# A change to a kernel

A Trainium2 kernel in Tile. Each change is traced through the code before it is run; then its result is given, and at the end why.

## The inputs

From the reference program:

~~~python
D_MODEL = 1024
BATCH = 1
SEQ = 512
DEPTH = 2
HEAD_DIM = 64
A_HEADS = 8
B_HEADS = 8
A_WIDTH = A_HEADS * HEAD_DIM
B_WIDTH = B_HEADS * HEAD_DIM
DECAY_LORA = 64
ICLR_LORA = 64
GATE_LORA = 160
A_COLS = 3 * A_WIDTH + DECAY_LORA + ICLR_LORA + GATE_LORA
B_COLS = 3 * B_WIDTH
EVEN_COLS = A_COLS + B_COLS
SB_BLOCK = 128
GN_EPS = 64e-5
LRU_WIDTH = 1280
LRU_BLOCKS = 10
LRU_BLOCK_DIM = LRU_WIDTH // LRU_BLOCKS
CONV_WIDTH = 4
LRU_C = 8.0
N_GROUPS = 4
EXPERTS_PER_GROUP = 4
N_EXPERTS = N_GROUPS * EXPERTS_PER_GROUP
EXPERT_TOPK = 2
D_EXPERT = 512
RMS_EPS = 1e-6
N_EVEN = (DEPTH + 1) // 2
N_ODD = DEPTH // 2
kernel_name = 'hybrid_rwkv7_stickbreak_rglru_hmoe'
~~~

The reference program's inputs, by name, type and shape:

~~~text
x: float32 [1, 512, 1024]
norm_mix: float32 [2, 1024]
norm_ffn: float32 [2, 1024]
w_in_even: float32 [1, 1024, 3360]
mu_a: float32 [1, 1824]
w0: float32 [1, 512]
decay_up: float32 [1, 64, 512]
a0: float32 [1, 512]
iclr_up: float32 [1, 64, 512]
gate_up: float32 [1, 160, 512]
k_k: float32 [1, 512]
k_a: float32 [1, 512]
r_k: float32 [1, 8, 64]
gn_w: float32 [1, 512]
gn_b: float32 [1, 512]
q_norm_g: float32 [1, 64]
k_norm_g: float32 [1, 64]
w_out_even: float32 [1, 1024, 1024]
w_in_odd: float32 [1, 1024, 2560]
conv_w: float32 [1, 4, 1280]
conv_b: float32 [1, 1280]
w_rgate: float32 [1, 10, 128, 128]
b_rgate: float32 [1, 1280]
w_igate: float32 [1, 10, 128, 128]
b_igate: float32 [1, 1280]
lru_lambda: float32 [1, 1280]
w_out_odd: float32 [1, 1280, 1024]
w_group: float32 [2, 1024, 4]
b_group: float32 [2, 4]
w_erouter: float32 [2, 1024, 16]
b_erouter: float32 [2, 16]
exp_w_gate: float32 [2, 16, 1024, 512]
exp_w_up: float32 [2, 16, 1024, 512]
exp_w_down: float32 [2, 16, 512, 1024]
~~~

## The kernel

This version passes the check below. Parts that the changes do not touch are left out, as marked.

~~~python
import math
from contextlib import ExitStack
import concourse.bass as bass
import concourse.tile as tile
from concourse import mybir
from concourse.masks import make_identity
F32 = mybir.dt.float32
F32R = mybir.dt.float32r
BF = mybir.dt.bfloat16
I32 = mybir.dt.int32
AF = mybir.ActivationFunctionType
OP = mybir.AluOpType
AX = mybir.AxisListType
PSUM = bass.MemoryType.PSUM
DRAM = bass.MemoryType.DRAM
T = 512
D = 1024
NT = 4
KD = 8
# ... lines 20 to 22 left out
NB = 10
NE = 16
DE = 512
RMS_EPS = 1e-6
GN_EPS = 64e-5
KAPPA = math.exp(-0.5)
FCOLS = 38336
RCOLS = 12288
SCOLS = 2560
SL = 96
POOL = ((1, 1), (3, 1), (5, 1))
P0, P1 = 7, 7
LOW = 6584
# ... lines 36 to 41 stand in the diff
STEP = (dict(p1=-2.79, d1=-1.08, p2=-0.60, a2=2.34, p3=4.56, d3=5.76, p4=10.94, a4=12.34),
        dict(p1=6.50, d1=7.25, p2=10.12, a2=10.45, p3=12.48, d3=12.59, p4=12.86, a4=19.57))
UNIT = (dict(z=-1.52, a1=-0.63, a2=1.23, a3=1.62, d1=3.40, d2=3.63, t=6.35, a4=7.04, av=15.18),
        dict(z=3.09, a1=3.93, a2=5.35, a3=6.11, d1=6.47, d2=8.15, t=12.47, a4=12.58),
        dict(a1=6.61, a2=7.18, a3=8.01, d1=9.71, d2=12.16, t=12.74, a4=12.82, av=21.09),
        dict(z=7.62, a1=8.27, a2=8.38, a3=10.60, d1=12.38, d2=12.84, t=13.92, a4=14.19),
        dict(a1=10.69, a2=11.58, a3=12.16, d1=14.20, d2=16.95, t=16.98, a4=19.49, av=23.90))
OUT = 23.91, 24.81
SPLIT = -3.19
FAR = 2.0 ** 100
class Arena:
    def __init__(self):
        self.free_list = []
# ... lines 55 to 63 left out
    def get(self, n, lo=0, hi=1 << 30):
        n = (n + 7) // 8 * 8
        fit = [(min(o + s, hi) - max(o, lo), max(o, lo)) for o, s in self.free_list]
        fit = [f for f in fit if f[0] >= n]
        if not fit:
            raise RuntimeError(f"arena full: want {n}, free {self.free_list}")
        return self.take(min(fit)[1], n)
    def take(self, o, n):
        i, (p, s) = next((i, f) for i, f in enumerate(self.free_list) if f[0] <= o and o + n <= f[0] + f[1])
        self.free_list[i:i + 1] = [f for f in ((p, o - p), (o + n, p + s - o - n)) if f[1]]
        return Buf(self, o, n)
# ... lines 75 to 84 left out
        self.ar, self.at, self.n = ar, o, n
        self.t, self.o = ar.tiles[o // 65536 * 65536], o % 65536
    def f(self, *shape, p=(0, 128), off=0):
        n = math.prod(shape) if shape else self.n
        ap = self.t[p[0]:p[1], self.o + off:self.o + off + n]
        return _shape(ap, shape)
# ... lines 91 to 93 left out
    def b(self, *shape, p=(0, 128)):
        n = math.prod(shape)
        ap = self.t[p[0]:p[1], self.o:self.o + (n + 1) // 2].bitcast(BF)
        return _shape(ap, shape)
# ... lines 98 to 101 left out
    def free(self):
        self.ar.put(self)
# ... lines 104 to 112 left out
class Ring:
    def __init__(self, ar, n, size, *where):
        self.bufs = [ar.get(size, *where) for _ in range(n)]
        self.i = 0
    def next(self):
        b = self.bufs[self.i % len(self.bufs)]
        self.i += 1
        return b
    def free(self):
        for b in self.bufs:
            b.free()
class Kern:
# ... lines 125 to 131 left out
    def constants(self):
        nc, ar, I = self.nc, self.ar, self.I
        self.switch([])
        self.X = ar.get(NT * D)
        self.rows2 = ar.get(128)
        x = I["x"].rearrange("b (t p) d -> p (b t) d", p=128)
        for t in range(NT):
            nc.sync.dma_start(self.X.f(NT, D)[:, t], x[:, t])
# ... lines 140 to 142 left out
        self.wraw, self.early = Ring(ar, 2, D, 7096), {}
# ... lines 144 to 154 left out
        R = self.rows.f()
        nc.gpsimd.memset(R, 0.0)
        q = nc.sync
        mu = I["mu_a"][0]
        q.dma_start(R[0:14], mu[0:1792].rearrange("(n p) -> n p", p=128))
        q.dma_start(R[14:15], mu[1696:1824].rearrange("(n p) -> n p", p=128))
        self.vo = {"mu": 0}
        o = 15
        for name in ("w0", "a0", "k_k", "k_a", "r_k", "gn_w", "gn_b"):
# ... lines 164 to 166 left out
            q.dma_start(R[o:o + 4], src.rearrange("(n p) -> n p", p=128))
# ... lines 168 to 170 left out
        for name in ("q_norm_g", "k_norm_g"):
            for s in range(2):
                q.dma_start(R[o:o + 1, s * 64:s * 64 + 64], I[name])
            self.vo[name] = o
            o += 1
        q.dma_start(R[o:o + 40], I["conv_w"][0].rearrange("w (n p) -> (w n) p", p=128))
        self.vo["conv_w"] = o
        o += 40
        for name in ("conv_b", "b_rgate", "b_igate", "lru_lambda"):
            q.dma_start(R[o:o + 10], I[name][0].rearrange("(n p) -> n p", p=128))
# ... lines 181 to 183 left out
        self.routers = [(ar.get(KD * 20), ar.get(24)) for _ in range(2)]
    def route_in(self):
        nc, I = self.nc, self.I
        q = nc.gpsimd
        for l, (w, b) in enumerate(self.routers):
            q.dma_start(w.f(KD, 20)[:, :, 0:4], I["w_group"][l].rearrange("(k p) n -> p k n", p=128))
            q.dma_start(w.f(KD, 20)[:, :, 4:20], I["w_erouter"][l].rearrange("(k p) n -> p k n", p=128))
            q.dma_start(b.f()[:, 0:4], I["b_group"][l:l + 1, :].to_broadcast([128, 4]))
            q.dma_start(b.f()[:, 4:20], I["b_erouter"][l:l + 1, :].to_broadcast([128, 16]))
            for k in range(KD):
                nc.gpsimd.tensor_scalar(w.f(KD, 20)[:, k], w.f(KD, 20)[:, k], self.gf(l, k), None, OP.mult)
    def gains(self):
        nc = self.nc
        pv = self.bank("o")
        nc.tensor.transpose(pv[:, 0:32], self.rows2.f()[0:32], self.ident[0:32, 0:32])
        nc.vector.tensor_copy(self.gfb.f(), pv[:, 0:32])
        self.rows2.free()
        self.gm = lambda l, k: self.gfb.f()[:, 16 + l * KD + k:17 + l * KD + k]
        self.gf = lambda l, k: self.gfb.f()[:, l * KD + k:l * KD + k + 1]
    def columns(self):
        nc = self.nc
        pv = self.bank("pj")
        nc.tensor.transpose(pv[:, 0:128], self.rows.f(), self.ident)
        self.VC = self.vcb.f()
        nc.vector.tensor_copy(self.VC, pv[:, 0:128])
        self.rows.free()
        V = self.dvb.f()
# ... lines 211 to 221 left out
    def gain(self, b, src, q=None):
        (q or self.nc.gpsimd).dma_start(b.f(), src.to_broadcast([128, D]))
    def bank(self, tag):
        return self.ps.tile([128, 512], F32, name=f"ps_{tag}", tag=tag, bufs=self.nb[tag])
    def rstd(self, t, ss, scr=None):
        nc, ar = self.nc, self.ar
        x = self.X.f(NT, D)[:, t]
        scr = scr or self.scr.next()
        s = ss.f()
        self.square = nc.scalar.activation(scr.b(D), x, AF.Square, accum_out=s[:, t:t + 1])
        self.after(nc.scalar.activation(s[:, 4 + t:5 + t], s[:, t:t + 1], AF.Ln, scale=1.0 / D, bias=self.eps[:, 0:1]))
        self.root = self.after(nc.scalar.activation(s[:, 8 + t:9 + t], s[:, 4 + t:5 + t], AF.Exp, scale=-0.5))
        return s[:, 8 + t:9 + t]
    def split(self, hi, lo, src, eng=None, g=None):
        if g is not None:
            a = self.nc.scalar.activation(hi, src, AF.Copy, scale=g)
            return a, self.nc.vector.scalar_tensor_tensor(lo, src, g, hi.bitcast(F32), OP.mult, OP.subtract)
        a = self.nc.scalar.activation(hi, src, AF.Copy)
        return a, (eng or self.nc.vector).tensor_tensor(lo, src, hi.bitcast(F32), OP.subtract)
    def behind(self, ins, first):
        self.tc.add_manual_dep(ins.ins, first.ins.name, mybir.DependencyInfo(
            mybir.DependencyClass.NoSync, mybir.DependencyReason.DATA), reason="order")
    def load_fm(self, w, c0, n):
        rv = self.wraw.next().f(KD, n)
        self.wload = self.nc.sync.dma_start(rv, w[:, c0:c0 + n].rearrange("(k p) n -> p k n", p=128))
        return rv
    def cut(self, rv, hold=None):
        n = rv.shape[-1]
        hi, lo = self.whi.next().r(KD, n), self.wlo.next().r(KD, n)
        for i, h in zip(self.split(hi, lo, rv), hold or ()):
            self.behind(i, h)
        return hi, lo
    def proj_fm(self, w, c0, n, tag="pj"):
        nc = self.nc
        hi, lo = self.early.pop(c0) if c0 in self.early else self.cut(self.load_fm(w, c0, n), self.hold)
        p = self.bank(tag)
        Hh, Hl = self.HTh.r(KD, T), self.HTl.r(KD, T)
        for k in range(KD):
            nc.tensor.matmul(p[0:n], hi[:, k], Hh[:, k], start=k == 0, stop=False)
            nc.tensor.matmul(p[0:n], hi[:, k], Hl[:, k], start=False, stop=False)
            nc.tensor.matmul(p[0:n], lo[:, k], Hh[:, k], start=False, stop=k == KD - 1)
        return p
    def shifted(self, c0, out):
# ... lines 265 to 267 left out
        t = self.scr.next().f()[:, 0:T]
        nc.gpsimd.memset(t[:, 0:1], 0.0)
        nc.scalar.activation(t[:, 1:T], p[:, 0:T - 1], AF.Copy, scale=self.VC[:, m:m + 1])
        nc.vector.scalar_tensor_tensor(out, p, self.one_mu(m), t, OP.mult, OP.add)
    def consts_even(self):
        nc, ar = self.nc, self.ar
# ... lines 274 to 281 left out
        for s in range(2):
            v = self.cm.f()[s * 64:s * 64 + 64]
            nc.gpsimd.affine_select(v[:, 0:64], v[:, 0:64], [[1, 64]], OP.is_gt, 0.0, base=0, channel_multiplier=-1)
# ... lines 285 to 289 left out
        nc.gpsimd.affine_select(self.late, self.late, [[-1, 128]], OP.is_gt, -FAR, base=0, channel_multiplier=1)
# ... lines 291 to 293 left out
    def lora(self):
        nc, ar, I = self.nc, self.ar, self.I
# ... lines 296 to 310 left out
        for p in range(4):
            z = self.bank("rw")
            nc.tensor.matmul(z, dv[:, 0, p * 128:p * 128 + 128], self.L1.f(), start=True, stop=True)
            sig.append(nc.scalar.activation(self.SG.f(4, T)[:, p], z, AF.Sigmoid, bias=self.v("w0", p)))
            z = self.bank("rw")
# ... lines 316 to 320 left out
    def switch(self, before, name="natural_log_exp_and_others"):
# ... lines 322 to 333 left out
    def pair(self, p):
        nc, ar = self.nc, self.ar
# ... lines 336 to 349 left out
        self.after(nc.scalar.activation(li.f(), c.f(), AF.Exp, scale=KAPPA))
# ... lines 351 to 354 left out
        b = self.bank("rw")
# ... lines 356 to 358 left out
        self.after(nc.scalar.activation(sq.f(), sq.f(), AF.Exp, scale=-0.5))
# ... lines 360 to 368 left out
        b = self.bank("rw")
# ... lines 370 to 392 left out
    def chunks(self, p, AR, BK):
        nc = self.nc
        for g in range(2):
            B = [self.bank("rw") for s in range(2)]
# ... lines 397 to 401 left out
            for s, b in enumerate(B):
                bv = b.rearrange("p (c x) -> p c x", c=4)
                for x, dst in ((0, self.AMa.f(4, 8, 2, 64)[:, :, :, s]), (1, self.AMr.f(4, 8, 2, 64)[:, :, :, s])):
                    m = self.cm.f(2, 1, 64)[:, x].to_broadcast([128, 4, 64])
                    nc.vector.tensor_tensor(dst[:, p, g * 4:g * 4 + 4], bv[:, :, x * 64:x * 64 + 64], m, OP.mult)
        for g in range(2):
            b = self.bank("rw")
            for i in range(4):
                nc.tensor.transpose(b[:, i * 128:i * 128 + 128], BK.f(8, 128)[:, g * 4 + i], self.ident)
            nc.scalar.activation(self.BT.f(4, 8, 128)[:, p, g * 4:g * 4 + 4], b.rearrange("p (c x) -> p c x", c=4), AF.Copy)
        BK.free()
    def inverse(self):
        nc, ar = self.nc, self.ar
        X = [self.AMa.f(32, 2, 64)[:, :, s] for s in range(2)]
        Z, XT = ar.get(1024), ar.get(1024)
        z, xt = Z.f(32, 32), XT.f(32, 32)
        for G in range(4):
            q = slice(32 * G, 32 * G + 32)
            s, g = divmod(G, 2)
            src = X[s][q, :, 32 * g:32 * g + 32].rearrange("p c i -> p i c")
# ... lines 422 to 425 left out
        for i in range(1, 32):
            w = i
            tv = tmp.f()[:, 0:i * w].rearrange("p (r j) -> p r j", r=w)
            nc.vector.tensor_tensor(tv, xt[:, 0:i, 0:w].rearrange("p j r -> p r j"),
                                    z[:, i:i + 1, 0:i].to_broadcast([128, w, i]), OP.mult)
            nc.vector.tensor_reduce(xt[:, i, 0:w], tv, AX.X, OP.add)
        tmp.free()
        Z.free()
        TT = ar.get(1024)
        for G in range(4):
            q = slice(32 * G, 32 * G + 32)
            s, g = divmod(G, 2)
            nc.vector.transpose(X[s][q, :, 32 * g:32 * g + 32].rearrange("p c i -> p i c"), xt[q])
# ... lines 439 to 442 left out
        for half in range(2):
            for s in range(2):
                b = self.bank("rw")
                lo, hi = slice(s * 64, s * 64 + 32), slice(s * 64 + 32, s * 64 + 64)
                for i in range(16):
                    c = half * 16 + i
                    nc.tensor.matmul(b[hi, i * 32:i * 32 + 32], X[s][lo, c, 32:64], TT.f(32, 32)[lo, c],
                                     start=True, stop=True, tile_position=(s * 64, s * 64 + 32))
                nc.scalar.activation(W.f(2, 512)[hi, half], b[hi], AF.Copy)
        for half in range(2):
            for s in range(2):
                b = self.bank("rw")
                lo, hi = slice(s * 64, s * 64 + 32), slice(s * 64 + 32, s * 64 + 64)
                for i in range(16):
                    c = half * 16 + i
                    nc.tensor.matmul(b[lo, i * 32:i * 32 + 32], W.f(32, 32)[hi, c], X[s][hi, c, 32:64],
                                     start=True, stop=True, tile_position=(s * 64 + 32, s * 64))
                nc.vector.tensor_copy(X[s][lo, half * 16:half * 16 + 16, 32:64], b[lo].rearrange("p (c i) -> p c i", c=16))
        W.free()
        TT.free()
    def values(self):
        nc, ar = self.nc, self.ar
# ... lines 465 to 468 left out
        last = self.bank("rw")
        for p in range(4):
            for g in range(2):
                b = self.bank("rw")
# ... lines 473 to 495 left out
    def step(self, c):
        nc, ar = self.nc, self.ar
# ... lines 498 to 504 left out
        def bank(i):
            B[i] = self.bank("rw")[:, 0:256].rearrange("p (a b) -> p a b", a=4)
            return B[i]
# ... lines 508 to 518 left out
        def a2():
            nc.scalar.activation(UV[q[0], c, :, 0], B[2][q[0]], AF.Copy)
# ... lines 521 to 525 left out
        def d3():
            if c:
                nc.vector.tensor_tensor(S, B[3], old, OP.add)
            nc.vector.tensor_tensor(S, S if c else B[3], self.LC.f(4, 8)[:, :, c:c + 1].to_broadcast([128, 4, 64]), OP.mult)
# ... lines 530 to 535 left out
        def a4():
            nc.scalar.activation(AR[:, :, c, 2], B[4], AF.Copy)
# ... lines 538 to 540 left out
    def a_out(self):
        nc, ar = self.nc, self.ar
        tags = "rw", "rw", "rw", "o"
# ... lines 544 to 550 left out
        def less():
            nc.vector.tensor_tensor(Y[p].f(8, 64), yo[p], B[p].rearrange("p (c i) -> p c i", c=8), OP.subtract)
# ... lines 553 to 574 left out
    def qkv(self, p):
        nc, ar = self.nc, self.ar
        w = self.I["w_in_even"][0]
        for i, g in ((0, self.qg8), (1, self.v("k_norm_g"))):
# ... lines 579 to 581 left out
            sq = self.scr.next().f()[:, 0:T]
# ... lines 583 to 592 left out
        v = self.scr.next().f()[:, 0:T]
        nc.scalar.activation(v, b, AF.Copy)
# ... lines 595 to 604 left out
    def attend(self, k):
# ... lines 606 to 611 left out
        def z():
# ... lines 613 to 631 left out
            for b in late:
# ... lines 633 to 635 left out
                m = self.late.rearrange("p (a n) -> p a n", a=1).to_broadcast([128, n, 128])
# ... lines 637 to 639 left out
        def a1():
            B["z"], B["s"] = self.z.pop(k), self.spq.next().f()
# ... lines 642 to 646 left out
        def d1():
            nc.vector.scalar_tensor_tensor(B["s"], B["z"], 0.0, B["s"], OP.min, OP.subtract, reverse1=True)
# ... lines 649 to 654 left out
        def a4():
            w = self.rsr.next().f()
# ... lines 657 to 678 left out
    def out_w(self, w, ks, lo=0):
        b = [self.ar.get(D, lo, 65536) for _ in ks] if lo else [self.ar.take(a, D) for a in WO0]
        self.WO = dict(zip(ks, b[::-1] if lo else b))
        for k in ks:
            self.nc.sync.dma_start(self.WO[k].f(), w[k * 128:k * 128 + 128, :])
    def out_in(self, k, y):
        nc, v = self.nc, self.YT[k].r(2, 2, 256)
        of = lambda: y().rearrange("p (h t) -> p h t", h=2)
        return (lambda: nc.scalar.activation(v[:, :, 0], of(), AF.Copy),
                lambda: nc.vector.tensor_tensor(v[:, :, 1], of(), v[:, :, 0].bitcast(F32), OP.subtract))
    def out_proj(self, ks):
        nc, ks = self.nc, list(ks)
        def weights(k, own):
            if own is None:
                h, l = self.whi.next().r(2, 512), self.wlo.next().r(2, 512)
                hi, lo = [h[:, n] for n in range(2)], [l[:, n] for n in range(2)]
                self.split(h, l, self.WO[k].f(2, 512))
                return hi, lo
            hi, lo = [[self.YT[own + 2 * x + n].r(2, 512)[:, 0] for n in range(2)] for x in range(2)]
            for n in range(2):
                self.split(hi[n], lo[n], self.WO[k].f(2, 512)[:, n])
            return hi, lo
# ... lines 701 to 707 left out
        def close(b, t):
            x = self.X.f(NT, 2, 512)[:, t]
            for n in range(2):
                add = nc.vector.tensor_tensor(x[:, n], x[:, n], b[n], OP.add)
                if t == NT - 1:
                    self.behind(add, self.chosen)
# ... lines 714 to 733 left out
    def norm_even(self):
        nc, ar = self.nc, self.ar
        self.HTh, self.HTl = self.rr.get(KD * T), self.rr.get(KD * T)
        self.gains()
        ss = ar.get(16)
        B = [self.bank(g) for g in ("pj", "pj", "rw", "rw", "rw", "at", "at", "o")]
        for t in range(NT):
            h = self.scr.next()
            r = self.rstd(t, ss, h)
            if t:
                self.behind(self.square, root)
            root = self.root
            last = root, nc.vector.tensor_scalar(h.f(), self.X.f(NT, D)[:, t], r, None, OP.mult)
            for k in range(KD):
                nc.tensor.transpose(B[k][:, t * 128:t * 128 + 128], h.f(KD, 128)[:, k], self.ident)
        self.early[LORA] = self.cut(self.early[LORA], last)
        for k in range(KD):
            self.hold = self.split(self.HTh.r(KD, T)[:, k], self.HTl.r(KD, T)[:, k], B[k], g=self.gm(0, k))
        ss.free()
    def even(self):
        nc, ar, I = self.nc, self.ar, self.I
# ... lines 755 to 757 left out
        self.scr.free()
        self.scr = Ring(ar, 3, T)
        self.X.free()
# ... lines 761 to 782 left out
        self.spq, self.rsr, self.w, self.z = Ring(ar, 2, T), Ring(ar, 4, T), {}, {}
        own = list(self.spq.bufs)
        *self.S, self.R1 = [ar.get(256) for _ in range(3)]
        self.spq.bufs += self.scr.bufs
# ... lines 787 to 796 left out
        self.X = ar.take(self.X.at, NT * D)
        x = I["x"].rearrange("b (t p) d -> p (b t) d", p=128)
        for t in range(NT):
            self.behind(nc.sync.dma_start(self.X.f(NT, D)[:, t], x[:, t]), self.wload)
# ... lines 801 to 807 left out
        for b in (self.AR, self.BV, self.G1, self.G2, self.gup, self.scr, self.bo, self.bo64):
            b.free()
    def even_out(self):
        nc, ar, I = self.nc, self.ar, self.I
        self.consts_moe()
        self.route_begin(0)
        self.prefetch(0, 1, bufs=[self.more])
        self.prefetch(0, P0, False)
# ... lines 816 to 818 left out
        self.dump("x1", self.X.f())
    def norm_odd(self):
        nc, ar = self.nc, self.ar
        ss, db, ones = ar.get(16), ar.get(NT * 128), ar.get(128)
        nc.gpsimd.memset(ones.f(), 1.0)
        D4 = db.f(NT, 128)
        for t in range(NT):
            self.finish(t)
            r = self.rstd(t, ss)
            nc.vector.tensor_scalar(D4[:, t], self.ident, r, None, OP.mult)
        b = self.bank("rw")
        for t in range(NT):
            nc.tensor.matmul(b[:, t * 128:t * 128 + 128], ones.f(), D4[:, t], start=True, stop=True)
        nc.scalar.activation(self.RT.f(), b, AF.Copy)
        for x in (ss, db, ones, self.held):
            x.free()
    def odd(self):
        nc, ar, I = self.nc, self.ar, self.I
        w = I["w_in_odd"][0]
        self.switch([self.silu])
        self.scr = Ring(ar, 6, T)
        self.RT = ar.get(T)
        self.wraw, self.whi, self.wlo = Ring(ar, 3, D), Ring(self.rr, 2, D), Ring(self.rr, 2, D)
# ... lines 842 to 851 left out
        R, TT, U = [ar.get(NB * T, WO1) for _ in range(3)]
        u, r, tt = U.f(NB, T), R.f(NB, T), TT.f(NB, T)
        wg = ar.get(2 * NB * 128)
        wgv = wg.f(2, NB, 128)
        for x, name in enumerate(("w_rgate", "w_igate")):
            self.behind(nc.sync.dma_start(wgv[:, x], I[name][0].rearrange("g i j -> i g j")), self.xload)
# ... lines 858 to 861 left out
        for g in range(NB):
            b = self.proj_fm(w, LRU + g * 128, 128, ("pj", "at")[g % 2])
            if g:
                self.behind(self.wload, self.xload)
            if not g:
                self.norm_odd()
            b = scaled(self.scr.next().f(), b)
# ... lines 869 to 871 left out
            z = self.bank("rw")
# ... lines 873 to 875 left out
            z = self.bank("rw")
            nc.tensor.matmul(z, wgv[:, 1, g], u[:, g], start=True, stop=True)
            i = self.scr.next().f()
# ... lines 879 to 883 left out
        def decay(g):
            exps.append(self.after(nc.scalar.activation(r[:, g], r[:, g], AF.Exp, scale=S[:, 30 + g:31 + g])))
            m = self.scr.next().f()
# ... lines 887 to 915 left out
        for b in (M, R, TT, wg, sc, self.RT, self.HTh, self.HTl, self.scr, self.wraw):
# ... lines 917 to 924 left out
        self.prefetch(1, P1)
# ... lines 926 to 928 left out
        self.dump("x3", self.X.f())
    def consts_moe(self):
        nc, ar = self.nc, self.ar
        self.io = ar.get(T)
        nc.gpsimd.iota(self.io.f(), [[1, T]], base=1, channel_multiplier=0, allow_small_or_imprecise_dtypes=True)
# ... lines 934 to 936 left out
        tri = ar.get(128)
        self.tri = tri.b(2, 128)
        nc.gpsimd.memset(self.tri, 1.0)
        nc.gpsimd.affine_select(self.tri[:, 0], self.tri[:, 0], [[1, 128]], OP.is_gt, 0.0, base=0, channel_multiplier=-1)
        self.rh = ar.get(NT * NE * 9 // 2)
        rh = self.rh.b(NT, NE, 9)
        pt = ar.get(8)
        nc.gpsimd.iota(pt.f()[:, 0:1], [[0, 1]], base=0, channel_multiplier=1, allow_small_or_imprecise_dtypes=True)
        for t in range(NT):
            nc.vector.memset(rh[:, t, :, 0], 128.0 * t - T)
            nc.vector.tensor_copy(rh[:, t, :, 1], pt.f()[:, 0:1].to_broadcast([128, NE]))
        pt.free()
        self.slot = ar.get(8)
        nc.gpsimd.iota(self.slot.f()[:, 0:1], [[0, 1]], base=T, channel_multiplier=1, allow_small_or_imprecise_dtypes=True)
# ... lines 951 to 957 stand in the diff
        self.wr, self.br = self.routers[l]
        self.lg, self.l = self.bank("o"), l
        o = [0]
        def sm(n):
            v = self.rb.f()[:, o[0]:o[0] + NT * n].rearrange("p (t n) -> p t n", t=NT)
            o[0] += NT * n
            return v
        self.R = {k: sm(n) for k, n in dict(LG=20, gm=1, e4=4, n4=4, c4=4, no=4, Em=16, M8=8, I8=8, oh=32, gd=4, gs=1,
                                            ex=1, den=1, g1=1, n=17).items()}
        self.R["EX"], self.R["ga"] = [self.R["oh"][:, :, i * 16:i * 16 + 16] for i in range(2)]
        self.OH = ar.get(NT * NE // 2, 0, LOW)
        self.pm = ar.get(NT * NE, 0, LOW)
        self.idx, self.sg = ar.get(NE, 0, LOW), ar.get(3 * NE, 0, LOW)
        self.sl, self.sel = Ring(ar, 2, NT * 64, 0, LOW), {}
        self.lastt = ar.get(8, 0, LOW)
# ... lines 973 to 986 stand in the diff
        for g in range(2):
            p = self.bank("rw")
            for k in range(4):
# ... lines 990 to 996 stand in the diff
            self.place(0, t)
        for k in range(KD):
            for s in range(2):
                q = slice(s * 64, s * 64 + 64)
                nc.tensor.matmul(lg[q], hv[:, k, q], W[:, k], start=k == 0, stop=k == KD - 1)
        r = self.rstd(t, self.ss)
        nc.vector.scalar_tensor_tensor(self.R["LG"][:, t], lg, r, self.br.f()[:, 0:20], OP.mult, OP.add)
        if t == 1:
            self.choose(0, 2)
        elif t > 1:
            self.choose(t, t + 1)
        if t == NT - 1:
# ... lines 1009 to 1017 stand in the diff
        bc = lambda a, w: a.to_broadcast([128, n, w])
        def top(x, m, e, c, w):
            V.tensor_reduce(m, x, AX.X, OP.max)
            V.tensor_tensor(e, x, bc(m, w), OP.is_equal)
            flat = lambda a: a.rearrange("p t n -> p (t n)")
            reset = self.rm4.f(NT, w)[:, 0:n]
            V.tensor_tensor_scan(flat(c), flat(reset), flat(e), 0.0, OP.mult, OP.add)
        G, E = R["LG"][:, :, 0:4], R["LG"][:, :, 4:20]
        top(G, R["gm"], R["e4"], R["c4"], 4)
        V.tensor_tensor(R["n4"], G, bc(R["gm"], 4), OP.not_equal)
        V.scalar_tensor_tensor(R["no"], R["c4"], 1.0, R["n4"], OP.not_equal, OP.max)
        x4 = R["no"].rearrange("p t (g b) -> p t g b", b=1).to_broadcast([128, n, 4, 4])
        E4 = lambda a: a.rearrange("p t (g b) -> p t g b", b=4)
        V.scalar_tensor_tensor(E4(R["Em"]), x4, -1e30, E4(E), OP.mult, OP.add)
        I8 = R["I8"].bitcast(mybir.dt.uint32)
        for t in range(n):
            V.max(R["M8"][:, t], R["Em"][:, t])
            V.max_index(I8[:, t], R["M8"][:, t], R["Em"][:, t])
        s = [128, 2, 16]
        for t in range(n):
            V.scalar_tensor_tensor(R["oh"][:, t].rearrange("p (a n) -> p a n", a=2), I8[:, t, 0:2].rearrange("p (a n) -> p a n", n=1).to_broadcast(s),
                                   1.0, self.io.f().rearrange("p (a n) -> p a n", a=1)[:, :, 0:16].to_broadcast(s), OP.add, OP.is_equal)
        self.chosen = V.tensor_tensor(self.OH.b(NT, NE)[:, t0:t1], R["oh"][:, :, 0:16], R["oh"][:, :, 16:32], OP.add)
    def place(self, t0, t1):
        nc, V, n, OH = self.nc, self.nc.vector, t1 - t0, self.OH.b(NT, NE)
        ps = self.bank("pj")
        for u in range(t0, t1):
            for t in range(u + 1):
                nc.tensor.matmul(ps[:, u * 16:u * 16 + 16], self.tri[:, t < u], OH[:, t], start=t == 0, stop=t == u)
# ... lines 1047 to 1055 stand in the diff
        X, sel = self.X.f(NT, KD, 2, 64), self.s0.f(NT, SL)
        for t in range(t0, t1):
            for k in range(KD):
# ... lines 1059 to 1079 stand in the diff
        late.append(V.tensor_tensor(ex, m2, m1, OP.subtract))
        late.append(V.tensor_tensor(EX, R["Em"], bc(m1, 16), OP.subtract))
        for i in late:
# ... lines 1083 to 1129 stand in the diff
                                          bounds_check=T - 1, oob_is_err=False)
    def across(self, xg, xt):
        nc = self.nc
        xh, xl = xt.r(KD, SL), xt.r(KD, SL, off=KD * SL)
        for g in range(2):
            p = self.bank("rw")
            for k in range(4):
                nc.tensor.transpose(p[:, k * SL:k * SL + SL], xg.f(KD, 128, p=(0, SL))[:, g * 4 + k], self.ident[0:SL, 0:SL])
            pv = p[:, 0:4 * SL].rearrange("p (k t) -> p k t", k=4)
            self.split(xh[:, g * 4:g * 4 + 4], xl[:, g * 4:g * 4 + 4], pv)
        return xh, xl
    def half(self, w, xh, xl, chunk):
        b = self.bank("pj")[0:SL]
        for c in range(2):
            for j, (hi, lo) in enumerate(chunk(w * 2 + c)):
# ... lines 1145 to 1151 stand in the diff
    def turn(self, hd, hb):
        nc = self.nc
        p = self.bank("rw")
        for k in range(4):
            nc.tensor.transpose(p[:, k * SL:k * SL + SL], hd[:, k * 128:k * 128 + 128], self.ident[0:SL, 0:SL])
        hh, hl = hb.r(4, SL), hb.r(4, SL, off=4 * SL)
        self.hidden = self.split(hh, hl, p[:, 0:4 * SL].rearrange("p (k t) -> p k t", k=4))
        return hh, hl
    def down(self, h, y, chunk, g=None):
        nc = self.nc
        hh, hl = h
        yb = [self.bank("at")[0:SL] for _ in range(2)]
        for c in range(2):
            for j, (hi, lo) in enumerate(chunk(4 + c)):
                k = c * 2 + j
                for n in range(2):
# ... lines 1168 to 1170 left out
                    nc.tensor.matmul(yb[n], hh[:, k], lo[:, cs], start=False, stop=k == 3)
        if y is None:
            return yb
        nc.scalar.activation(y[:, 0], yb[0], AF.Copy, scale=g)
# ... lines 1175 to 1179 left out
    def weights(self, l, e, i):
# ... lines 1181 to 1184 left out
        return I["exp_w_down"][l].rearrange("e (c k p) n -> (e c) p k n", c=2, p=128), e * 2 + i % 2, (2, D)
    def load(self, l, e, i):
        src, r, shape = self.weights(l, e, i)
        b = self.wt.next()
        while len(self.loads) >= 6 * NE - 6 and (b is self.more or self.X.at <= b.at < self.X.at + NT * D):
            b = self.wt.next()
# ... lines 1191 to 1197 left out
    def prefetch(self, l, n, first=True, bufs=None):
        if first:
            self.wt, self.ahead, self.loads = Ring(self.ar, 0, 2048), {}, []
            top = [FCOLS - 2048 * i - 2048 for i in range(13)]
            self.slots_at = top if l else top[:P0] + [LOW + 2048 * i for i in range(3)] + top[P0:]
            self.order = [(e - x // 4, x) for e in range(NE) for x in range(6) if e >= x // 4]
        m = len(self.wt.bufs)
        for i in range(m, m + n):
            self.wt.bufs.append(bufs[i - m] if bufs else self.ar.take(self.slots_at.pop(0), 2048))
            e, c = self.order[i]
            self.ahead[e, c] = self.load(l, e, c)
    def chunk(self, l, e, i):
        shape = self.weights(l, e, i)[2]
        raw = self.ahead.pop((e, i)) if (e, i) in self.ahead else self.load(l, e, i)
        parts = []
        h = shape[0] // 2
# ... lines 1214 to 1226 stand in the diff
                    self.behind(v, self.hidden[1])
            parts += [(hi[:, n], lo[:, n]) for n in range(h)]
        return parts
    def moe(self, l):
        nc, ar, rr = self.nc, self.ar, self.rr
        X, XB = self.X, [Buf(ar, self.X.at + i * 2048, 2048) for i in range(2)]
# ... lines 1233 to 1249 stand in the diff
        G = self.sg.f(NE, 3, p=(0, SL))
        prev = None
        fetch = lambda e: self.gather(xgr.bufs[e % 2], IX[:, e:e + 1])
        turned = lambda e: self.across(xgr.bufs[e % 2], xtr.bufs[e % 2])
# ... lines 1254 to 1262 stand in the diff
            if e < NE - 2:
                self.slots(e + 2)
                fetch(e + 2)
            if e:
# ... lines 1267 to 1272 stand in the diff
                self.down(h, y, prev[1], G[:, e - 1, 1:2])
                self.scatter(l, y, IX[:, e - 1:e])
            prev = hd, part
        e = NE - 1
        xh, xl = nxt
        part = lambda i: self.chunk(l, e, i)
        hd = hr.next().f(p=(0, SL))
        r = G[:, e, 2:3]
        self.front(hd, self.half(0, xh, xl, part), r)
        h = self.turn(prev[0], hb)
        y = yr.next().f(2, 512, p=(0, SL))
        self.down(h, y, prev[1], G[:, e - 1, 1:2])
        self.scatter(l, y, IX[:, e - 1:e])
        for i in range(2, 6):
            self.ahead[e, i] = self.load(l, e, i)
        b = self.half(1, xh, xl, part)
        first = part(4)
        nc.vector.scalar_tensor_tensor(hd, b, r, hd, OP.mult, OP.mult)
        h = self.turn(hd, hb)
        self.overflow(l, xgr.bufs[0], xtr.bufs[0], hr.bufs[0], xtr.bufs[1], yr.bufs[1], XB[0])
        for t in range(NT):
            self.xload = nc.sync.dma_start(X.f(NT, D)[:, t], self.YD[l][t * 128:t * 128 + 128, :])
        yb = self.down(h, None, lambda i: first if i == 4 else part(i))
        g, more = G[:, e, 1:2], self.more
# ... lines 1297 to 1300 left out
        else:
            self.more = self.swap(F32R)
            held = rr.take(self.more, 2560)
        yh, yl = [held.r(2, 512, p=(0, SL), off=i * D) for i in range(2)]
        sel = held.r(NT, 128, p=(0, SL), off=2 * D)
        nc.vector.tensor_scalar(held.r(T, p=(0, SL), off=2 * D), self.io.f(p=(0, SL)), self.lastt.f(p=(0, SL))[:, 0:1], None, OP.is_equal)
        for n in range(2):
            nc.scalar.activation(yh[:, n], yb[n], AF.Copy, scale=g)
            nc.vector.scalar_tensor_tensor(yl[:, n], yb[n], g, yh[:, n].bitcast(F32), OP.mult, OP.subtract)
        for b in (*self.wt.bufs, self.sp, xgr, hr, yr, self.idx, self.sg, self.lastt):
            if b not in XB and b is not more:
                b.free()
        self.held = held
        def finish(t):
            for n in range(2):
                p = self.bank("rw")
                nc.tensor.matmul(p, sel[:, t], yh[:, n], start=True, stop=False)
                nc.tensor.matmul(p, sel[:, t], yl[:, n], start=False, stop=True)
                x = X.f(NT, 2, 512)[:, t, n]
# ... lines 1320 to 1323 left out
        self.HTh, self.HTl = rr.get(KD * T), rr.get(KD * T)
        both = [held.r(D, p=(0, SL), off=i * D) for i in range(2)]
        for k, tag in enumerate(("pj", "pj", "rw", "rw", "rw", "o", "at", "at")):
            B = self.bank(tag)
            for t in range(NT):
                nc.tensor.matmul(B[:, t * 128:t * 128 + 128], X.f(NT, KD, 128)[:, t, k], self.ident, start=t == 0, stop=False, skip_group_check=True)
            for i, yk in enumerate(both):
                nc.tensor.matmul(B, yk[:, k * 128:k * 128 + 128], sel.rearrange("p a b -> p (a b)"), start=False, stop=i == 1, skip_group_check=True)
            self.split(self.HTh.r(KD, T)[:, k], self.HTl.r(KD, T)[:, k], B, g=self.gm(1, k))
    def overflow(self, l, xg, xt, hd, hb, yb, wt):
        nc, ar, tc = self.nc, self.ar, self.tc
        ext = self.ext.i(17)
        n = nc.values_load(ext[0:1, 16:17], min_val=0, max_val=2 * T // (SL + 1))
        y = yb.f(2, 512, p=(0, SL))
        free = [self.sp.bufs[(self.sp.i + i) % 4] for i in range(2)]
        at = self.X.at + 2048
        pc, rc, sel, ix, sg = [Buf(ar, at + i * 256, 256) for i in range(5)]
        with tc.If(n > 0):
            nc.gpsimd.memset(xg.f(p=(0, SL)), 0.0)
            with tc.For_i(0, NE, 1) as e:
                x = nc.values_load(ext[0:1, bass.ds(e, 1)], min_val=0, max_val=(T - 1) // SL)
                nc.vector.tensor_copy(pc.f(NT, 1), self.pm.f(NT, NE)[:, :, bass.ds(e, 1)])
                nc.vector.tensor_copy(rc.b(NT, 1, 9), self.rh.b(NT, NE, 9)[:, :, bass.ds(e, 1), :])
                with tc.For_i(0, x, 1):
                    nc.vector.tensor_scalar(pc.f()[:, 0:NT], pc.f()[:, 0:NT], -float(SL), None, OP.add)
                    nc.vector.tensor_tensor(sel.b(NT, SL), self.io.f().rearrange("p (a n) -> p a n", a=1)[:, :, 0:SL].to_broadcast([128, NT, SL]),
                                            pc.f(NT, 1).to_broadcast([128, NT, SL]), OP.is_equal)
                    nc.vector.tensor_scalar(rc.b(NT, 9)[:, :, 2], pc.f()[:, 0:NT], -1.0, 1.0, OP.mult, OP.add)
                    b = self.bank("o")
                    self.rows_of(b[0:SL, 0:9], sel.b(NT, SL), rc.b(NT, 9))
                    nc.vector.tensor_reduce(sg.f()[0:SL, 0:3], b[0:SL, 0:9].rearrange("p (c k) -> p c k", c=3), AX.X, OP.add)
                    nc.vector.tensor_scalar(ix.i(1, p=(0, SL)), sg.f()[0:SL, 0:1], self.slot.f()[0:SL, 0:1], None, OP.add)
                    self.gather(xg, ix.i(1))
                    xh, xl = self.across(xg, xt)
                    def chunk(i):
                        src, r, shape = self.weights(l, e, i)
                        raw = wt.f(*shape)
                        nc.sync.dma_start(raw, src[bass.ds(r, 1)].rearrange("a p k n -> p (a k) n"))
                        parts = []
                        h = shape[0] // 2
                        for j in range(2):
                            b = free[j]
                            hi, lo = b.r(h, shape[1]), b.r(h, shape[1], off=1024)
                            self.split(hi, lo, raw[:, j * h:j * h + h])
                            parts += [(hi[:, n], lo[:, n]) for n in range(h)]
                        return parts
                    r = sg.f()[0:SL, 2:3]
                    self.front(hd.f(p=(0, SL)), self.half(0, xh, xl, chunk), r)
                    b = self.half(1, xh, xl, chunk)
                    nc.vector.scalar_tensor_tensor(hd.f(p=(0, SL)), b, r, hd.f(p=(0, SL)), OP.mult, OP.mult)
                    self.down(self.turn(hd.f(p=(0, SL)), hb), y, chunk, sg.f()[0:SL, 1:2])
                    self.scatter(l, y, ix.i(1))
        for b in (self.ext, self.pm, self.sl):
# ... lines 1377 to 1381 left out
    def run(self):
        tc, nc = self.tc, self.nc
        with ExitStack() as ctx:
            ap = ctx.enter_context(tc.tile_pool(name="arena", bufs=1))
            self.ps = ctx.enter_context(tc.tile_pool(name="ps", bufs=1, space=PSUM))
            self.dr = ctx.enter_context(tc.tile_pool(name="dr", bufs=1, space=DRAM))
            self.nb = {"pj": 2, "rw": 3, "at": 2, "o": 1}
            self.ar, self.rr = ar, rr = Arena(), Arena()
            ar.add(ap.tile([128, FCOLS], F32, name="A"), FCOLS)
            rr.add(ap.tile([128, RCOLS], F32R, name="R"), RCOLS)
            self.HD = self.dr.tile([T, D], F32, name="HD")
            self.YD = [self.dr.tile([T, D], F32, name=f"YD{l}") for l in range(2)]
            self.constants()
            self.sw = ctx.enter_context(ExitStack())
            self.more = self.swap(F32)
            self.scr = Ring(ar, 4, D)
            self.whi = Ring(rr, 2, D)
            self.wlo = Ring(rr, 2, D)
            self.even()
            self.more = ar.take(self.more, SCOLS)
# ... lines 1402 to 1404 left out
            rr.drop(self.more, SCOLS)
            self.more = ar.take(self.swap(F32), SCOLS)
            self.moe(1)
            for t in range(NT):
                self.finish(t)
                nc.sync.dma_start(self.out.rearrange("b (t p) d -> p (b t) d", p=128)[:, t], self.X.f(NT, D)[:, t])
# ... lines 1411 to 1416 left out
def kernel(**inputs):
# ... lines 1418 to 1426 left out
    out = nc.dram_tensor("out_0_dram", (1, T, D), F32, kind="ExternalOutput").ap()
# ... lines 1428 to 1431 left out
~~~

## The check

Each version is built for the chip and then run in the instruction-level simulator with its race detector on. The run must end, and the outputs must be finite and agree with the reference within bounds. A version can fail by a data race, a semaphore race, a deadlock, NaN or inf, wrong values, a read of memory that it has not written, or a refusal by the build. The simulator fills memory that was never written with NaN and refuses most reads of bytes that still belong to an earlier tile. Tile gives a tile its slot at its first write; tiles of one tag take their slots in the order in which the code first writes them, while other ready work may be reordered; a deadlock over slots is found when the kernel is built.

## Change 1, to the kernel above

~~~diff
--- before.py
+++ after.py
@@ -36,6 +36,7 @@
 MID = LOW + 3 * 2048
 WO0 = [LOW + D * i for i in range(5)] + [20152 + D * i for i in range(3)]
 WO1 = LOW + 7056
+YR = 17352
 FLY = 5
 QQ = 3
 ITER = 8.2
@@ -951,7 +952,9 @@
     def route_begin(self, l):
         nc, ar, I = self.nc, self.ar, self.I
         lo = (MID, LOW)[l]
-        self.ss, self.rb, self.s0 = ar.get(16, lo), ar.get(504, lo), ar.get(NT * SL, lo)
+        end = (YR, 1 << 30)[l]
+        self.rb = ar.get(504, MID) if l else ar.take(end, 504)
+        self.ss, self.s0 = ar.get(16, lo, end), ar.get(NT * SL, lo, end)
         self.gn = ar.get(D, lo)
         self.gain(self.gn, I["norm_ffn"][l:l + 1, :])
         self.scr, self.ht = Ring(ar, 3, D, lo), Ring(ar, 2, D, lo)
@@ -973,14 +976,8 @@
     def route_tile(self, t):
         nc = self.nc
         h = self.scr.next()
-        if t < NT - 1:
-            nc.gpsimd.tensor_tensor(h.f(), self.X.f(NT, D)[:, t], self.gn.f(), OP.mult)
-            nc.scalar.dma_start(self.HD[t * 128:t * 128 + 128, :], h.f())
-        else:
-            def later():
-                self.behind(nc.vector.tensor_tensor(h.f(), self.X.f(NT, D)[:, t], self.gn.f(), OP.mult), self.cut0)
-                nc.gpsimd.dma_start(self.HD[t * 128:t * 128 + 128, :], h.f())
-            self.last_rows = later
+        nc.gpsimd.tensor_tensor(h.f(), self.X.f(NT, D)[:, t], self.gn.f(), OP.mult)
+        (nc.gpsimd if t == NT - 1 else nc.scalar).dma_start(self.HD[t * 128:t * 128 + 128, :], h.f())
         nc.scalar.dma_start(self.YD[self.l][t * 128:t * 128 + 128, :], self.X.f(NT, D)[:, t])
         W, lg = self.wr.f(KD, 20), self.lg[:, t * 20:t * 20 + 20]
         hv = self.ht.next().f(KD, 128)
@@ -990,7 +987,7 @@
                 nc.tensor.transpose(p[:, k * 128:k * 128 + 128], self.X.f(NT, KD, 128)[:, t, g * 4 + k], self.ident)
             pv = p.rearrange("p (k t) -> p k t", k=4)
             if g:
-                nc.vector.tensor_copy(hv[:, 4:8], pv)
+                self.copied = nc.vector.tensor_copy(hv[:, 4:8], pv)
             else:
                 nc.scalar.activation(hv[:, 0:4], pv, AF.Copy)
         if t == NT - 1:
@@ -1009,9 +1006,6 @@
             self.first(0, t)
             self.place(t, NT)
             self.first(t, NT)
-            self.sel[0], self.p0 = self.sl.next().b(NT, SL), self.bank("rw")
-            self.match(0)
-            self.rows_of(self.p0[0:SL, 0:3], self.sel[0], self.rh.b(NT, NE, 9)[:, :, 0, 0:3])
     def choose(self, t0, t1):
         nc, V, n = self.nc, self.nc.vector, t1 - t0
         R = {k: v[:, t0:t1] for k, v in self.R.items()}
@@ -1047,9 +1041,12 @@
         pm, rh = self.pm.f(NT, NE)[:, t0:t1], self.rh.b(NT, NE, 9)
         V.scalar_tensor_tensor(pm, ps[:, t0 * 16:t1 * 16].rearrange("p (t n) -> p t n", t=n), 1.0, OH[:, t0:t1], OP.add, OP.mult)
         s = [128, n, SL]
-        V.tensor_tensor(self.s0.f(NT, SL)[:, t0:t1], self.io.f().rearrange("p (a n) -> p a n", a=1)[:, :, 0:SL].to_broadcast(s),
+        self.placed = V.tensor_tensor(self.s0.f(NT, SL)[:, t0:t1], self.io.f().rearrange("p (a n) -> p a n", a=1)[:, :, 0:SL].to_broadcast(s),
                         pm[:, :, 0:1].to_broadcast(s), OP.is_equal)
-        V.tensor_scalar(rh[:, t0:t1, :, 2], pm, -1.0, 1.0, OP.mult, OP.add)
+        rest = V.tensor_scalar(rh[:, t0:t1, :, 2], pm, -1.0, 1.0, OP.mult, OP.add)
+        if not t0:
+            for i in (self.placed, rest):
+                self.behind(i, self.copied)
     def first(self, t0, t1):
         if not t0:
             self.x0 = [self.bank("at") for _ in range(2)]
@@ -1059,21 +1056,23 @@
                 b = self.x0[k // 4][:, k % 4 * SL:k % 4 * SL + SL]
                 for s in range(2):
                     self.nc.tensor.matmul(b[s * 64:s * 64 + 64], X[:, t, k, s], sel[:, t], start=t == 0 and k % 4 == 0, stop=t == NT - 1, skip_group_check=True)
-    def match(self, e, t0=0, t1=NT):
-        s = [128, t1 - t0, SL]
-        self.nc.vector.tensor_tensor(self.sel[e][:, t0:t1], self.io.f().rearrange("p (a n) -> p a n", a=1)[:, :, 0:SL].to_broadcast(s),
-                                     self.pm.f(NT, NE)[:, t0:t1, e:e + 1].to_broadcast(s), OP.is_equal)
+    def match(self, e):
+        s = [128, NT, SL]
+        return self.nc.vector.tensor_tensor(self.sel[e], self.pi[:, 256:256 + SL].rearrange("p (a n) -> p a n", a=1).to_broadcast(s),
+                                            self.pm.f(NT, NE)[:, :, e:e + 1].to_broadcast(s), OP.is_equal)
     def route(self, l):
         nc, ar, V, R = self.nc, self.ar, self.nc.vector, self.R
         bc = lambda a, n: a.to_broadcast([128, NT, n])
         OH, rh = self.OH.b(NT, NE), self.rh.b(NT, NE, 9)
         self.pi = self.bank("o")
-        self.slots(0, 0, 1)
+        nc.scalar.activation(self.pi[:, 256:256 + SL], self.io.f()[:, 0:SL], AF.Copy)
         r = self.ss.f()[:, 8:12].rearrange("p (t n) -> p t n", t=NT)
         for c in range(6, 9):
-            V.tensor_copy(rh[:, :, :, c], bc(r, NE))
+            nc.scalar.activation(rh[:, :, :, c], bc(r, NE), AF.Copy)
             if c < 8:
-                V.tensor_tensor(r, r, rh[:, :, 0:1, c], OP.subtract)
+                self.behind(V.tensor_tensor(r, r, rh[:, :, 0:1, c], OP.subtract), self.placed)
+        self.slots(0, 2, 3)
+        self.slots(1, 0, 1)
         gd, gs, ex, den, g1, EX, ga = [R[k] for k in ("gd", "gs", "ex", "den", "g1", "EX", "ga")]
         late = [V.tensor_tensor(gd, R["LG"][:, :, 0:4], bc(R["gm"], 4), OP.subtract)]
         m1, m2 = [R["M8"][:, :, i:i + 1] for i in range(2)]
@@ -1083,47 +1082,60 @@
             self.behind(i, self.cut0)
         for a in (gd, ex, EX):
             self.after(nc.scalar.activation(a, a, AF.Exp))
-        V.tensor_reduce(gs, gd, AX.X, OP.add)
+        for b in (self.scr, self.ht, self.ss, self.s0, self.gn):
+            b.free()
+    def gates(self):
+        nc, ar, V, R = self.nc, self.ar, self.nc.vector, self.R
+        bc = lambda a, n: a.to_broadcast([128, NT, n])
+        OH, rh = self.OH.b(NT, NE), self.rh.b(NT, NE, 9)
+        gs, gd, ex, den, g1, EX, ga = [R[k] for k in ("gs", "gd", "ex", "den", "g1", "EX", "ga")]
+        self.behind(V.tensor_reduce(gs, gd, AX.X, OP.add), self.lastlo)
         V.tensor_scalar(den, ex, 1.0, None, OP.add)
         V.tensor_tensor(den, den, gs, OP.mult)
         V.reciprocal(g1, den)
         V.tensor_tensor(ga, OH, EX, OP.mult)
         V.tensor_tensor(ga, ga, bc(g1, 16), OP.mult)
         for c in range(3, 6):
-            V.tensor_copy(rh[:, :, :, c], ga)
+            nc.scalar.activation(rh[:, :, :, c], ga, AF.Copy)
             if c < 5:
                 V.tensor_tensor(ga, ga, rh[:, :, :, c], OP.subtract)
-        self.slots(0, 1, 3)
-        nx = self.bank("rw")
+        self.slots(0, 0, 2)
+        self.slots(1, 1, 3)
+        nx, n = self.bank("rw"), (T - 1) // SL
         for t in range(NT):
-            nc.tensor.matmul(nx[:, 0:16], self.tri[:, 1], OH[:, t], start=t == 0, stop=t == NT - 1)
-        ex = R["n"].rearrange("p t n -> p (t n)")
-        V.tensor_scalar(ex[:, 0:16], nx[:, 0:16], float(SL), None, OP.is_gt)
-        for j in range(2, (T - 1) // SL + 1):
-            V.tensor_scalar(ex[:, 17:33], nx[:, 0:16], float(SL) * j, None, OP.is_gt)
-            V.tensor_tensor(ex[:, 0:16], ex[:, 0:16], ex[:, 17:33], OP.add)
+            m = nc.tensor.matmul(nx[:, 0:16], self.tri[:, 1], OH[:, t], start=t == 0, stop=t == NT - 1)
+            if not t:
+                self.behind(m, self.closed)
+        ex, s = R["n"].rearrange("p t n -> p (t n)"), [128, NE, n]
+        more = R["LG"].rearrange("p t n -> p (t n)")[:, 0:NE * n].rearrange("p (a n) -> p a n", a=NE)
+        V.tensor_tensor(more, nx[:, 0:16].rearrange("p (a n) -> p a n", n=1).to_broadcast(s),
+                        self.io.f()[:, SL - 1:n * SL:SL].rearrange("p (a n) -> p a n", a=1).to_broadcast(s), OP.is_gt)
+        V.tensor_reduce(ex[:, 0:16], more, AX.X, OP.add)
         V.tensor_reduce(ex[:, 16:17], ex[:, 0:16], AX.X, OP.add)
-        self.ext = ar.get(24, 0, LOW)
+        self.ext = ar.get(24, 0, self.slots_at[0])
         V.tensor_copy(self.ext.i(17), ex[:, 0:17])
-        for b in (self.scr, self.ht, self.ss, self.rb, self.s0, self.OH, self.gn):
+        for b in (self.rb, self.OH):
             b.free()
     def slots(self, e, a=0, b=3):
         nc, V = self.nc, self.nc.vector
-        p = self.pi[0:SL, e * 9:e * 9 + 9] if e else self.p0[0:SL, 0:9]
+        p = self.pi[0:SL, e * 9:e * 9 + 9]
         sg = self.sg.f(NE, 3, p=(0, SL))[:, e]
-        if e:
+        if e not in self.sel:
             self.sel[e] = self.sl.next().b(NT, SL)
-            self.match(e)
-        if e or a:
-            self.rows_of(p[:, a * 3:b * 3], self.sel[e], self.rh.b(NT, NE, 9)[:, :, e, a * 3:b * 3])
+            m = self.match(e)
+            if e < 2:
+                self.behind(m, self.placed)
+        self.rows_of(p[:, a * 3:b * 3], self.sel[e], self.rh.b(NT, NE, 9)[:, :, e, a * 3:b * 3], behind=self.closed)
         V.tensor_reduce(sg[:, a:b], p.rearrange("p (c k) -> p c k", c=3)[:, a:b], AX.X, OP.add)
         if not a:
             V.tensor_scalar(self.idx.i(NE, p=(0, SL))[:, e:e + 1], sg[:, 0:1], self.slot.f()[0:SL, 0:1], None, OP.add)
             if e == NE - 1:
                 V.tensor_scalar(self.lastt.f(p=(0, SL))[:, 0:1], sg[:, 0:1], self.slot.f()[0:SL, 0:1], 1.0, OP.add, OP.add)
-    def rows_of(self, out, sel, rh, t0=0, t1=NT):
-        for t in range(t0, t1):
-            self.nc.tensor.matmul(out, sel[:, t], rh[:, t], start=t == 0, stop=t == NT - 1)
+    def rows_of(self, out, sel, rh, behind=None):
+        for t in range(NT):
+            m = self.nc.tensor.matmul(out, sel[:, t], rh[:, t], start=t == 0, stop=t == NT - 1)
+            if behind and not t:
+                self.behind(m, behind)
     def gather(self, xg, ix):
         self.nc.gpsimd.indirect_dma_start(out=xg.f(p=(0, SL)), out_offset=None, in_=self.HD[:, :],
                                           in_offset=bass.IndirectOffsetOnAxis(ap=ix[0:SL], axis=0),
@@ -1145,7 +1157,8 @@
                 k = c * 4 + j
                 self.nc.tensor.matmul(b, xh[:, k], hi, start=k == 0, stop=False)
                 self.nc.tensor.matmul(b, xl[:, k], hi, start=False, stop=False)
-                self.nc.tensor.matmul(b, xh[:, k], lo, start=False, stop=k == KD - 1)
+                m = self.nc.tensor.matmul(b, xh[:, k], lo, start=False, stop=k == KD - 1)
+        self.closed = m
         return b
     def front(self, hd, b, r):
         self.silu = self.nc.scalar.activation(hd, b, AF.Silu, scale=r)
@@ -1214,13 +1227,13 @@
         for j in range(2):
             b = self.sp.next()
             hi, lo = b.r(h, shape[1]), b.r(h, shape[1], off=1024)
-            pool = e > 0 and (i, j) in POOL
+            pool = (i, j) in (POOL if e else POOL[1:])
             a, v = self.split(hi, lo, raw[:, j * h:j * h + h], self.nc.gpsimd if pool else None)
             self.lastlo = v
             if e == 0:
                 self.behind(a, self.root)
                 if not pool:
-                    self.behind(v, self.cut0)
+                    self.behind(v, self.cut0 if i else self.placed if j else self.chosen)
             if e == NE - 2 and i == 5:
                 self.behind(a, self.hidden[0])
                 if not pool:
@@ -1233,17 +1246,18 @@
         self.sp, xtr, hb = Ring(rr, 4, 2048), Ring(rr, 2, 2 * KD * SL), rr.get(8 * SL)
         xt = xtr.bufs[0]
         nxt = xt.r(KD, SL), xt.r(KD, SL, off=KD * SL)
+        part0 = self.chunk(l, 0, 0)
         for k in range(KD):
             self.cut0 = self.split(nxt[0][:, k], nxt[1][:, k], self.x0[k // 4][:, k % 4 * SL:k % 4 * SL + SL], g=self.gf(l, k))[1]
-        self.last_rows()
         self.prefetch(l, 5, False)
         self.prefetch(l, 1, False, XB[0:1])
         if l:
             self.prefetch(l, 1, False, [self.more])
         self.prefetch(l, 1, False, XB[1:2])
+        self.closed = None
         self.route(l)
-        hr, yr, xgr = Ring(ar, 2, DE), Ring(ar, 2, D), Ring(ar, 2, D)
-        self.prefetch(l, 1, False)
+        room = 0, self.slots_at[0]
+        hr, xgr = Ring(ar, 2, DE, *room), Ring(ar, 2, D, *room)
         for b in xgr.bufs:
             nc.gpsimd.memset(b.f(p=(0, SL)), 0.0)
         IX = self.idx.i(NE)
@@ -1254,9 +1268,8 @@
         for e in range(NE - 1):
             xh, xl = nxt
             if e == 0:
-                self.slots(1)
                 fetch(1)
-            part = lambda i, e=e: self.chunk(l, e, i)
+            part = lambda i, e=e: self.chunk(l, e, i) if e or i else part0
             hd = hr.next().f(p=(0, SL))
             r = G[:, e, 2:3]
             self.front(hd, self.half(0, xh, xl, part), r)
@@ -1267,6 +1280,10 @@
                 h = self.turn(prev[0], hb)
             b = self.half(1, xh, xl, part)
             nc.vector.scalar_tensor_tensor(hd, b, r, hd, OP.mult, OP.mult)
+            if not e:
+                self.gates()
+                yr = Ring(ar, 2, D, *room)
+                self.prefetch(l, 1, False)
             nxt = turned(e + 1)
             if e:
                 y = yr.next().f(2, 512, p=(0, SL))
~~~

### Trace

1. Hunks in order.
 - Constants: `YR = 17352` is added.
 - `route_begin`: `rb` (504 columns) moves to a fixed address for layer 0; `ss` and `s0` are bounded by `end`.
 - `route_tile`: the last tile's product goes to GpSimd; `copied` is recorded; the early match, `p0` and first `rows_of` for expert 0 go.
 - `place`: `placed`, with order edges behind `copied`.
 - `match`: reads the iota from PSUM bank `pi`, columns 256 to 351.
 - `route`: copies the iota into `pi`; ACT writes `rh` columns 6 to 8; calls `slots(0, 2, 3)` and `slots(1, 0, 1)`.
 - `gates`: new; writes `rh` columns 3 to 5, finishes experts 0 and 1, forms `ext`, frees `rb` and `OH`.
 - `slots`, `rows_of`: expert 0 uses `pi[0:96, 0:9]`; `sel` is filled on first use.
 - `half`: records `closed`.
 - `chunk`: other Pool choices and order edges for expert 0.
 - `moe`: `part0` early, `room`, `gates()` after `half(1)` of e = 0, then `yr` and one prefetch.

2. Space for layer 0. `YR + 504` is 17856, and `38336 - 2048*10` is also 17856, so `rb` ends where the tenth top slot begins. Seven top slots, the three at `LOW` and the tops 21952 and 19904 are taken first, leaving `slots_at[0]` = 17856. From `MID` = 6584 + 6144 = 12728 to 17352 there are 4624 columns. If no other buffer sits there, `hr` (1024) and `xgr` (2048) leave 1552; with `rb` freed that is 2056 contiguous, and `yr` needs 2048. Layer 1 has `slots_at[0]` = 38336 - 26624 = 11712, and 11712 - 6584 = 5128 holds 1024 + 2048 + 2048 = 5120. Where `X` and other survivors lie is partly left out, but nothing printed shows an overflow.

3. Is the PSUM iota legal for `match`? `tensor_tensor` takes `pi` (PSUM) and `pm` (SBUF), so only one tensor input is from PSUM, which the Trainium skill's PSUM page allows. ACT writes the iota as fp32, a 4-byte type. Later matmuls with `start=True` into columns 0 to 143 clear written-bits over the bank but not data, by the same page, and VectorE reads data. Tile serializes two engines on one bank. The `o` bank's previous user, `lg`, has its last read in `route_tile`, before `pi` is first written. This use holds.

4. New names. `copied` is set at g = 1 before `place(0, t)` runs. `placed` and `chosen` are set before `part0`. `closed` is None in `route`, and `if behind and not t` skips it; in `gates`, `half` has set it. `lastlo` comes from `chunk`. Each exists when used. The row product for the last tile still precedes its DMA through `h`, which Tile tracks.

5. Order in `moe`, e = 0, built from the unchanged lines around the hunks:
 - `fetch(1)`, with index column 1 from `slots(1, 0, 1)`;
 - `self.front(hd, self.half(0, ...), r)`, using `G[:, 0, 2:3]` from `slots(0, 2, 3)`;
 - unchanged: `if e < NE - 2:`, `self.slots(e + 2)`, `fetch(e + 2)`, so `slots(2)` with a = 0, b = 3;
 - `half(1)`, the multiply, then `if not e: self.gates()`.
 The old numbering confirms it: the previous hunk ends at old line 1262, the next begins at 1267 inside `if e:`, and the four lines between are the `slots(e + 2)` block. `slots(2)` is therefore traced before `gates()`.

6. What does `slots(2)` read? `rows_of(p[:, 0:9], self.sel[2], rh[:, :, 2, 0:9])` multiplies all nine columns. Columns 0 and 1 come from `consts_moe`, 2 from `place`, 6 to 8 from `route`. Columns 3 to 5 are written only by `nc.scalar.activation(rh[:, :, :, c], ga, AF.Copy)` in `gates`, which is traced later. Tile orders by access history in traced order, so those writes become a WAR successor of this matmul rather than its source. No later line recomputes expert 2: the loop at e = 1 calls `slots(3)`. The gate `G[:, 2, 1:2]` therefore stays built from old bytes.

7. What are those bytes in layer 0? `self.rh = ar.get(NT * NE * 9 // 2)` is cut from arena `A` and only parts of it are written. The arena was used throughout the even stage, so the bytes are probably leftover fp32 words; the exact earlier owner cannot be fixed from the printed lines. In bf16 units the element index is (t*16 + 2)*9 + c = 144t + 18 + c, so column 4 sits on the low half of a word. Low mantissa bits read as bf16 have an all-ones exponent about once in 256. Column 4 offers 4 * 128 = 512 of these, about two expected. One NaN or inf is enough: the matmul multiplies it by a 0 or 1 in `sel`, 0 times inf or NaN is NaN, and the sum over 128 rows gives NaN in all 96 slots. Never-written bytes are NaN as well. `tensor_reduce` carries it to `sg[:, 1]`, `down` scales expert 2's rows by it, and `scatter` sends them to `YD[0]`.

8. A second question: does `sel[0]` survive until `gates`? `self.sl` is `Ring(ar, 2, ...)`. Call 0 (expert 0) takes buffer 0, call 1 (expert 1) buffer 1, and call 2, in `slots(2)`, takes buffer 0 again. `gates` then runs `slots(0, 0, 2)`; since 0 is in `self.sel`, no new match is made, and the product uses expert 2's selection with expert 0's `rh` columns. `idx[:, 0:1]` thus names expert 2's tokens, while the features in `self.x0` belong to expert 0. Expert 0's output is scattered to wrong rows, with gates that are mostly zero. Expert 1 is safe: `slots(1, 1, 3)` runs before `slots(3)` reuses buffer 1. Tile orders the overwrite, so it is no race; it is deterministic wrong data.

9. Remaining places. The gate arithmetic uses `R` views in `rb`, freed only at the end of `gates`. `more` has 16*5 = 80 entries, exactly `LG`'s 4*20, and `LG`'s last reader has been traced by then. The strided iota `SL - 1 : 5*SL : SL` gives 96, 192, ..., 480, five thresholds as in the old loop. The order edges join instructions on the same engine and point to earlier-traced ones, so no cycle appears.

10. Weighing. Two faults are certain on any schedule: expert 2's gate comes from bytes not yet filled, and expert 0's selection buffer is overwritten. The first is met first. Leftover fp32 words very probably make expert 2's gate NaN, so a non-finite value is the expected sight. If the old bytes happen to be finite, wrong values follow from both faults.

Verdict before the run: it produces NaN or inf (chance of passing: 3 in 100).

### Result

The version produced NaN or inf.

~~~text
NonfiniteError: A_63 has 1 nan elements, 0.08680555555555555%
~~~

## Trying a fix

Steps 6 and 7 found it. One NaN at 0.0868% means 1152 elements, which is 128 × 9, one `rh` operand of `slots(2)`; A_63 is likely the arena. Expert 2's slots must follow `gates()`, which also cures step 8's reuse of `sel[0]`.

~~~diff
--- before.py
+++ after.py
@@ -1274,5 +1274,5 @@
             r = G[:, e, 2:3]
             self.front(hd, self.half(0, xh, xl, part), r)
-            if e < NE - 2:
+            if 0 < e < NE - 2:
                 self.slots(e + 2)
                 fetch(e + 2)
@@ -1283,4 +1283,6 @@
             if not e:
                 self.gates()
+                self.slots(2)
+                fetch(2)
                 yr = Ring(ar, 2, D, *room)
                 self.prefetch(l, 1, False)
~~~

All nine columns of `rh` are written before `slots(2)` reads them, and experts 0 and 1 are finished before `self.sl` hands buffer 0 to expert 2. `fetch(2)` fills `xgr.bufs[0]`, while `turned(1)` reads `xgr.bufs[1]`, and expert 2 is first turned at e = 1. No allocation moves, so the space totals stay. The remaining risk is a later fault that the NaN hid, in the gates or in layer 1; the printed lines show none. Chance of passing: 87 in 100.

The patched version passed the check.

The run confirms that nothing else in the change fails this check, layer 1 included; the patched version was not run on a chip. The patch cures the fault: expert 2's product reads filled columns, and `sel[0]` is finished before its buffer is reused. It gives up issuing `slots(2)` and `fetch(2)` ahead of expert 0's `half(1)`. No run tested the two cures apart. Another mend would keep the fetch early: split expert 2's columns as the change splits expert 1's, and give `self.sl` a third buffer. It was not run, and whether the arena has room for that buffer rests on left-out lines.

## Why change 1 failed

The deciding rule comes from the code: each gate column has to be written before the product that reads it, since Tile orders a read only after writes traced before it. In the passing kernel the same `slots(e + 2)` call was safe, because `route` filled columns 3 to 5 before the loop began. A chip would be harmed too: the program order would feed it unset gates for expert 2, NaN or not (not run).

The trace in hindsight. The forecast was right. Steps 5 to 7 decided it. Step 9 is false: "the order edges join instructions on the same engine". For e = 0 the Pool set is `POOL[1:]`, which holds (3, 1), so the last `lastlo` before `gates` is a GpSimd instruction, while the reduce behind it is on VectorE. Step 2's sum leaves out the 24 columns of `self.ext`; it rested on left-out lines, and the patched version shows that the layout fits. Step 7's leftover bytes were a guess; a single NaN in the slice supports it. Step 7's "NaN in all 96 slots" holds for a NaN; an inf in a row that expert 2 takes would give inf, not NaN, in the slot that selects it. Step 8 is wrong that `idx[:, 0:1]` would name expert 2's tokens: column 2 is expert 0's `1 - pm`, which is 1 where expert 0 did not take the token, so slot j would get the token's number plus 1 + j; the rows are wrong all the same. In step 5 only three of the four lines between the hunks are the `slots(e + 2)` block; the fourth is `if e:`.

To carry over. When a change moves part of a table's filling later, list every reader of the row, loop prefetches included, and check that each is traced after the last column that it reads is written and before a ring reuses the buffer of its input.
